# A change to a kernel

A Trainium2 kernel in Tile. Each change is traced through the code before it is run; then its result is given, and at the end why.

## The inputs

From the reference program:

~~~python
D_MODEL = 1024
BATCH = 1
SEQ = 1024
DEPTH = 1
CHUNK = 64
PLE_DIM = 256
HG_HEADS = 4
HG_DK = 128
HG_DV = (D_MODEL // 2) // HG_HEADS
HG_WIDTH = HG_HEADS * HG_DV
ML_HEADS = 4
ML_DV = (D_MODEL // 2) // ML_HEADS
ML_DQK = ML_DV // 2
ML_WIDTH = ML_HEADS * ML_DV
MIX_WIDTH = HG_WIDTH + ML_WIDTH
CONV_K = 4
D_FF = ((8 * D_MODEL + 3 * 256 - 1) // (3 * 256)) * 256
ALPHA = float((2 * DEPTH) ** 0.25)
BETA = float((8 * DEPTH) ** -0.25)
LN_EPS = 1e-5
RMS_EPS = 1e-6
ML_I_BIAS = -2.0
ML_F_BIAS_LO = 3.0
ML_F_BIAS_HI = 6.0
PROJ_SIZES = (
    HG_HEADS * HG_DK,
    HG_HEADS * HG_DK,
    HG_WIDTH,
    HG_WIDTH,
    ML_HEADS * ML_DQK,
    ML_HEADS * ML_DQK,
    ML_WIDTH,
    ML_WIDTH,
    ML_HEADS,
    ML_HEADS,
)
PROJ_WIDTH = sum(PROJ_SIZES)
kernel_name = "hymba_hgrn2_mlstm_deepnorm_block"
_first_inputs = setup_inputs
_narrow_inputs = setup_inputs
~~~

The reference program's inputs, by name, type and shape:

~~~text
x: float32 [1, 1024, 1024]
p: float32 [1, 1, 1024, 256]
w_in: float32 [1, 1024, 3592]
b_in: float32 [1, 3592]
hg_lb_logits: float32 [2, 512]
ml_conv_w: float32 [1, 4, 512]
ml_conv_b: float32 [1, 512]
hg_norm_g: float32 [1, 512]
ml_norm_g: float32 [1, 512]
w_out: float32 [1, 1024, 1024]
ln1_g: float32 [1, 1024]
ln1_b: float32 [1, 1024]
w_ffn_gate: float32 [1, 1024, 2816]
w_ffn_up: float32 [1, 1024, 2816]
w_ffn_down: float32 [1, 2816, 1024]
ln2_g: float32 [1, 1024]
ln2_b: float32 [1, 1024]
ple_w_proj: float32 [1, 256, 1024]
ple_w_gate: float32 [1, 1024, 1024]
ple_b_gate: float32 [1, 1024]
~~~

## The kernel

This version passes the check below.

~~~python
from contextlib import ExitStack
import numpy as np
import concourse.bass as bass
import concourse.tile as tile
from concourse import mybir
from concourse._compat import with_exitstack
F32 = mybir.dt.float32
F32R = mybir.dt.float32r
U8 = mybir.dt.uint8
AF = mybir.ActivationFunctionType
OP = mybir.AluOpType
AX = mybir.AxisListType
PSUM = bass.MemoryType.PSUM
DRAM = bass.MemoryType.DRAM
P = 128
S = 1024
D = 1024
NC = 8
KT = 8
DFF = 2816
NF = DFF // P
HB = 512
LEVELS = (1, 2, 4, 8, 16, 32, 64)
ALPHA = 2.0 ** 0.25
LN_EPS = 1e-5
RMS_EPS = 1e-6
NEG = -1e30
class Ctx:
    pass
@with_exitstack
def block_kernel(ctx, tc, a, out):
    g = Ctx()
    g.tc, g.nc, g.a, g.out = tc, tc.nc, a, out
    nc = tc.nc
    g.act, g.dve, g.pool, g.pe, g.sp = nc.scalar, nc.vector, nc.gpsimd, nc.tensor, nc.sync
    consts = ctx.enter_context(tc.tile_pool(name="consts", bufs=1))
    dram = ctx.enter_context(tc.tile_pool(name="dram", bufs=1, space=DRAM))
    xt = ctx.enter_context(tc.tile_pool(name="xt", bufs=4))
    mp = ctx.enter_context(tc.tile_pool(name="mp", bufs=16))
    g.hv_d = dram.tile([NC, P, 512], F32, name="hv_d")
    g.mv_d = dram.tile([NC, P, 512], F32, name="mv_d")
    g.mq_d = dram.tile([NC, P, 4, P], F32, name="mq_d")
    g.x1_d = dram.tile([NC, P, D], F32, name="x1_d")
    g.pp_d = dram.tile([NC, P, D], F32, name="pp_d")
    g.h_d = dram.tile([NF, P, S], F32, name="h_d")
    def const(name, p_=consts):
        t = p_.tile(list(a[name].shape), F32, name="c_" + name, bufs=1)
        g.sp.dma_start(t, a[name])
        return t
    def big(name):
        return xt.tile([P, KT, HB], F32R, tag="big", bufs=4, name=name)
    def mtile(name):
        return mp.tile([P, HB], F32, tag="m", bufs=16, name=name)
    def split(hi, lo, raw):
        g.act.copy(hi, raw)
        g.dve.tensor_sub(lo, raw, hi.bitcast(F32))
    def mm3(acc, lhs, rhs, first, last):
        (lh, ll), (rh, rl) = lhs, rhs
        g.pe.matmul(acc, lh, rh, start=first, stop=False)
        g.pe.matmul(acc, lh, rl, start=False, stop=False)
        g.pe.matmul(acc, ll, rh, start=False, stop=last)
    def weights(pool_, width, nraw, nhl):
        def wtile(src, n=1024):
            raw = pool_.tile([P, width], F32, name="wraw", bufs=nraw)
            g.sp.dma_start(raw[:, :n], src)
            hi = pool_.tile([P, width], F32R, name="whi", bufs=nhl)
            lo = pool_.tile([P, width], F32R, name="wlo", bufs=nhl)
            split(hi[:, :n], lo[:, :n], raw[:, :n])
            return hi, lo
        return wtile
    def bcast(nm, p_, n=D):
        t = p_.tile([P, n], F32, name="b_" + nm, bufs=1)
        g.sp.dma_start(t, bass.AP(tensor=a[nm].tensor, offset=a[nm].offset, ap=[[0, P], [1, n]]))
        return t
    g.const, g.big, g.mtile, g.split, g.mm3, g.weights, g.bcast = const, big, mtile, split, mm3, weights, bcast
    g.ident = const("ident")
    g.ln1c = const("ln1c")
    g.m8 = consts.tile([P, 8], F32)
    g.dve.memset(g.m8, -0.5)
    def ln_rows(y, p_):
        st = p_.tile([P, 2, 6], F32, name="st6")
        for s in range(2):
            g.dve.bn_stats(st[:, s], y[:, s * HB:(s + 1) * HB])
        mv = p_.tile([P, 2], F32, name="mvs")
        g.dve.bn_aggr(mv, st)
        ve = p_.tile([P, 1], F32, name="ve")
        g.dve.tensor_scalar(ve, mv[:, 1:2], LN_EPS, None, op0=OP.add)
        rs = p_.tile([P, 1], F32, name="rsd")
        g.pool.tensor_tensor(rs, ve, g.m8[:, :1], op=OP.pow)
        g.dve.tensor_scalar(y, y, mv[:, 0:1], rs, op0=OP.subtract, op1=OP.mult)
    g.ln_rows = ln_rows
    g.mix = {}
    with tc.tile_pool(name="wp", bufs=3) as wp:
        g.wp = wp
        g.wtile = weights(wp, 1056, 2, 3)
        with ExitStack() as es:
            mixers(g, es)
        with ExitStack() as es:
            out_proj(g, es)
    with ExitStack() as es:
        ffn_up(g, es)
    with ExitStack() as es:
        ffn_down(g, es)
def mixers(g, es):
    a, act, dve, pool, pe, sp = g.a, g.act, g.dve, g.pool, g.pe, g.sp
    wtile, mm3, split, mtile = g.wtile, g.mm3, g.split, g.mtile
    ident = g.ident
    kc = es.enter_context(g.tc.tile_pool(name="kc", bufs=1))
    mx = es.enter_context(g.tc.tile_pool(name="mx", bufs=2))
    ps = es.enter_context(g.tc.tile_pool(name="psA", bufs=1, space=PSUM))
    def bank(tag, shape, name):
        return ps.tile(shape, F32, tag=tag, bufs={"ft": 2, "hg": 3, "ml": 3}[tag], name=name)
    xh, xl = [], []
    for b in range(2):
        xh.append(g.big("xh"))
        xl.append(g.big("xl"))
    def load_x(k):
        for b in range(2):
            raw = mtile("xraw")
            act.dma_start(raw, a["xT"][:, k, b * HB:(b + 1) * HB])
            split(xh[b][:, k], xl[b][:, k], raw)
    mvg = [wtile(a["wt0"][:, kk], 1056) for kk in range(2)]
    gts = kc.tile([P, NC, 8], F32)
    accs = [bank(("ft", "ft", "hg", "hg", "hg", "ml", "ml", "ml")[t], [P, 512], f"tok{t}") for t in range(NC)]
    def xs(t, k):
        tt = slice((t % 4) * P, (t % 4 + 1) * P)
        return xh[t // 4][:, k, tt], xl[t // 4][:, k, tt]
    def ws(hl, k, n):
        return tuple(w[:, (k % 4) * n:(k % 4 + 1) * n] for w in hl[k // 4])
    for k in range(KT):
        load_x(k)
        for t in range(NC):
            mm3(accs[t][:, :264], xs(t, k), ws(mvg, k, 264), k == 0, k == KT - 1)
    btok = g.bcast("btok", kc, 1032)
    fbias = g.const("fbias", kc)
    lbl = g.const("lbl", kc)
    convw = g.const("convw", kc)
    convb = g.const("convb", kc)
    normg = g.const("normg", kc)
    causal = g.const("causal", kc)
    eye4 = g.const("eye4", kc)
    def stage(nm):
        return mx.tile([P, HB], F32, name="st", bufs=2)
    def put_tok(c, acc, off, n, dst):
        vs = stage("vs")
        dve.tensor_add(vs[:, :n], acc[:, :n], btok[:, off:off + n])
        if n == 264:
            dve.tensor_copy(gts[:, c], vs[:, 256:264])
        act.dma_start(dst, vs[:, 0:256])
    for t in range(NC):
        put_tok(t, accs[t], 0, 264, g.mv_d[t, :, 0:256])
    def tok_group(nm, off, dst, d0):
        hl = [wtile(a[nm][:, kk], 1024) for kk in range(2)]
        for t in range(NC):
            acc = bank("ft", [P, 512], "ft")
            for k in range(KT):
                mm3(acc[:, :256], xs(t, k), ws(hl, k, 256), k == 0, k == KT - 1)
            put_tok(t, acc, off, 256, dst[t, :, d0:d0 + 256])
    def f_tile(i, evac):
        hi, lo = (t[:, :1024].rearrange("p (k f) -> p k f", k=KT) for t in wtile(a["wf"][i]))
        for b in range(2):
            acc = bank("ft", [P, 512], "ft")
            for k in range(KT):
                mm3(acc, (hi[:, k], lo[:, k]), (xh[b][:, k], xl[b][:, k]), k == 0, k == KT - 1)
            evac(b, acc)
    tok_group("wt1", 264, g.mv_d, 256)
    sm = {}
    for nm in ("ab", "en", "u1", "cr", "lf", "ig"):
        sm[nm] = kc.tile([P, NC, 4], F32, name="gp_" + nm)
    z = gts[:, :, 4:8]
    ab, en, u1, cr = sm["ab"], sm["en"], sm["u1"], sm["cr"]
    dve.scalar_tensor_tensor(ab, z, -1.0, z, op0=OP.mult, op1=OP.max)
    act.activation(en, ab, AF.Exp, scale=-1.0)
    dve.tensor_scalar(u1, en, 1.0, None, op0=OP.add)
    act.activation(ab, u1, AF.Ln)
    dve.scalar_tensor_tensor(cr, u1, -1.0, en, op0=OP.add, op1=OP.subtract)
    dve.reciprocal(u1, u1)
    dve.tensor_mul(cr, cr, u1)
    dve.tensor_sub(ab, ab, cr)
    dve.scalar_tensor_tensor(sm["lf"], z, 0.0, ab, op0=OP.min, op1=OP.subtract)
    dve.tensor_copy(sm["ig"], gts[:, :, 0:4])
    nfb = kc.tile([P, 4], F32)
    dve.tensor_scalar(nfb, fbias[:, 0:4], -1.0, None, op0=OP.mult)
    lb = kc.tile([P, 4], F32)
    omlb = kc.tile([P, 4], F32)
    le = kc.tile([P, 4, 2], F32)
    lm = kc.tile([P, 4], F32)
    dve.tensor_max(lm, lbl[:, :, 0], lbl[:, :, 1])
    for r in range(2):
        dve.tensor_sub(le[:, :, r], lbl[:, :, r], lm)
    act.activation(le, le, AF.Exp)
    dve.tensor_add(lm, le[:, :, 0], le[:, :, 1])
    dve.reciprocal(lm, lm)
    dve.tensor_mul(lb, le[:, :, 0], lm)
    dve.tensor_mul(omlb, le[:, :, 1], lm)
    for j in range(4):
        up = mx.tile([P, 3 + S], F32, name="upad", bufs=1)
        dve.memset(up[:, 0:3], 0.0)
        def conv_evac(b, acc):
            act.activation(up[:, 3 + b * HB:3 + (b + 1) * HB], acc, AF.Identity,
                           bias=fbias[:, 8 + j:9 + j], scale=1.0)
            r = stage("st")
            s0 = b * HB
            dve.tensor_scalar(r, up[:, s0:s0 + HB], convw[:, j, 0:1], convb[:, j:j + 1], op0=OP.mult, op1=OP.add)
            for k in range(1, 4):
                dve.scalar_tensor_tensor(r, up[:, s0 + k:s0 + k + HB], convw[:, j, k:k + 1], r,
                                         op0=OP.mult, op1=OP.add)
            act.activation(r, r, AF.Silu)
            act.dma_start(g.mq_d[4 * b:4 * b + 4, :, j].rearrange("c p t -> p c t"),
                          r.rearrange("p (c t) -> p c t", c=4))
        f_tile(8 + j, conv_evac)
    def staged(nm, n=512):
        t = g.wp.tile([P, 1056], F32, name="wraw", bufs=2)
        sp.dma_start(t[:, :n], a[nm].rearrange("p h t -> p (h t)"))
        return t[:, :n].rearrange("p (h t) -> p h t", t=P)
    sel = kc.tile([P, 2, P], F32R)
    selr = staged("sel")
    dve.tensor_copy(sel, selr[:, 0:2])
    lhsD = [kc.tile([P, P], F32R, name=f"lhsD{i}") for i in range(2)]
    wrow = [kc.tile([P, P], F32R, name=f"wrow{i}") for i in range(2)]
    for i in range(2):
        dve.tensor_copy(lhsD[i], selr[:, 2])
        dve.tensor_copy(wrow[i], selr[:, 3])
    ind = staged("ind")
    rhsD = [kc.tile([P, 4, P], F32R, name="rhsD0")] * 2
    dve.tensor_copy(rhsD[0], ind)
    rcol = [kc.tile([64, P], F32, name=f"rcol{i}") for i in range(2)]
    for i in range(2):
        dve.memset(rcol[i], 0.0)
    lvl = kc.tile([P, 7, 256], U8)
    for l0, l1 in ((0, 4), (4, 7)):
        n = (l1 - l0) * 256
        raw = g.wp.tile([P, 1056], F32, name="wraw", bufs=2)
        rv = raw[:, :n].rearrange("p (l t) -> p l t", t=256)
        sp.dma_start(rv, a["lvl"][:, l0:l1])
        dve.tensor_copy(lvl[:, l0:l1], rv)
    ones_row = kc.tile([4, P], F32)
    dve.memset(ones_row, 1.0)
    Cst = kc.tile([P, 2, 129], F32)
    dve.memset(Cst, 0.0)
    mst = [kc.tile([4, 1], F32, name=f"mst{i}") for i in range(2)]
    dve.memset(mst[0], 0.0)
    mixT = g.mix
    for k in (4, 5, 6, 7, 0, 1, 2, 3):
        for b in range(2):
            mixT[k, b] = mtile(f"mix{k}")
    def rms(tag, views, scale_r):
        sq = mx.tile([P, 4, P], F32, name="sq", bufs=1)
        for sl, v in views:
            act.activation(sq[:, sl], v, AF.Square)
        ss = mx.tile([P, 4], F32, name="ss" + tag)
        dve.tensor_reduce(ss, sq, axis=AX.X, op=OP.add)
        if scale_r is not None:
            dve.tensor_mul(ss, ss, scale_r)
            dve.tensor_mul(ss, ss, scale_r)
        dve.tensor_scalar(ss, ss, 1.0 / P, RMS_EPS, op0=OP.mult, op1=OP.add)
        rs = mx.tile([P, 4], F32, name="rs" + tag)
        pool.tensor_tensor(rs, ss, g.m8[:, :4], op=OP.pow)
        if scale_r is not None:
            dve.tensor_mul(rs, rs, scale_r)
        on = mx.tile([P, 4, P], F32, name="on" + tag, bufs=1)
        for sl, v in views:
            n = len(range(4)[sl])
            dve.tensor_mul(on[:, sl], v, rs[:, sl][:, :, None].to_broadcast([P, n, P]))
        return on
    def mlstm(c):
        i = c % 2
        qk = mx.tile([P, 4, P], F32, name="mqk")
        sp.dma_start(qk, g.mq_d[c])
        v = mx.tile([P, 4, 129], F32, name="mv")
        sp.dma_start(v[:, :, 0:P], g.mv_d[c].rearrange("p (h d) -> p h d", h=4))
        dve.memset(v[:, :, P:P + 1], 1.0)
        pg = bank("ml", [P, 2, P], "pg")
        pe.transpose(pg[0:4, 0], sm["ig"][:, c], ident)
        pe.transpose(pg[0:4, 1], sm["lf"][:, c], ident)
        mprev, mnew = mst[i], mst[1 - i]
        def row(nm, dt=F32, bufs=1):
            return mx.tile([4, P], dt, name=nm, bufs=bufs)
        gg = row("g")
        dve.tensor_tensor_scan(gg, ones_row, pg[0:4, 1], 0.0, op0=OP.mult, op1=OP.add)
        ar = row("ar")
        dve.tensor_sub(ar, pg[0:4, 0], gg)
        M = row("M")
        dve.tensor_tensor_scan(M, ar, ar, mprev, op0=OP.max, op1=OP.max)
        dve.tensor_add(mnew, gg[:, P - 1:P], M[:, P - 1:P])
        nme = mx.tile([4, 1], F32, name="nme")
        dve.tensor_scalar(nme, M[:, P - 1:P], -1.0, None, op0=OP.mult)
        mt = row("mt")
        dve.tensor_add(mt, gg, M)
        act.activation(rcol[i][32:36], mt, AF.Exp, scale=-1.0)
        act.activation(rcol[i][0:4], ar, AF.Exp, bias=nme, scale=1.0)
        wi = row("wi")
        act.activation(wi, M, AF.Exp, bias=mprev, scale=-1.0)
        mh = row("mh", F32R)
        dve.tensor_scalar(mh, M, -1.0, None, op0=OP.mult)
        ml = row("ml")
        dve.scalar_tensor_tensor(ml, M, -1.0, mh.bitcast(F32), op0=OP.mult, op1=OP.subtract)
        eb = eye4[0:4, :, None].to_broadcast([4, 4, P])
        dve.tensor_mul(rhsD[i][0:4], mh.bitcast(F32)[:, None, :].to_broadcast([4, 4, P]), eb)
        dve.tensor_mul(rhsD[i][32:36], ml[:, None, :].to_broadcast([4, 4, P]), eb)
        ah = row("ah", F32R)
        dve.tensor_copy(ah, ar)
        dve.tensor_copy(lhsD[i][64:68], ah.bitcast(F32))
        dve.tensor_sub(lhsD[i][96:100], ar, ah.bitcast(F32))
        wh = row("wh", F32R)
        dve.tensor_copy(wh, wi)
        dve.tensor_copy(wrow[i][0:4], wh.bitcast(F32))
        dve.tensor_sub(wrow[i][32:36], wi, wh.bitcast(F32))
        pc = bank("ml", [P, 64], "pc")
        pe.transpose(pc, rcol[i], ident[0:64, 0:64])
        cols = mx.tile([P, 64], F32, name="cols")
        act.copy(cols, pc)
        pw = bank("ml", [P, 2, P], "pw")
        for p in range(2):
            pe.matmul(pw[:, p], sel[:, p], wrow[i], start=True, stop=True)
        qw = mx.tile([P, 2, P], F32, name="qw", bufs=1)
        dve.scalar_tensor_tensor(qw, qk[:, 0:2], 0.125, pw, op0=OP.mult, op1=OP.mult)
        wold = mx.tile([P, 2], F32, name="wold")
        dve.tensor_copy(wold, pw[:, :, P - 1])
        pd = bank("ml", [P, 4, P], "pd")
        pe.matmul(pd, lhsD[i], rhsD[i], start=True, stop=True)
        E = mx.tile([P, 4, P], F32, name="E")
        dve.tensor_tensor(E, pd, causal[:, None, :].to_broadcast([P, 4, P]), op=OP.min)
        act.activation(E, E, AF.Exp)
        for q in range(2):
            pr = slice(64 * q, 64 * q + 64)
            pq = bank("ml", [P, 2, P], "pq")
            for p in range(2):
                pe.matmul(pq[:, p], qk[pr, 2 + p], qk[pr, p], start=True, stop=True)
            Eq = E[:, q::2]
            dve.scalar_tensor_tensor(Eq, pq, 0.125, Eq, op0=OP.mult, op1=OP.mult)
        pk = bank("ml", [P, 2, P], "pk")
        for p in range(2):
            pe.transpose(pk[:, p], qk[:, 2 + p], ident)
        kws = mx.tile([P, 4, 64], F32, name="kws", bufs=1)
        dve.tensor_mul(kws, pk.rearrange("p a (b d) -> p (a b) d", b=2),
                       cols[:, 0:4, None].to_broadcast([P, 4, 64]))
        views = []
        den = mx.tile([P, 4], F32, name="den")
        for q in range(2):
            pr = slice(64 * q, 64 * q + 64)
            pn = bank("ml", [P, 2, 129], "pn")
            for p in range(2):
                pe.matmul(pn[:, p], E[:, 2 * p + q], v[:, 2 * p + q], start=True, stop=c == 0)
                if c:
                    pe.matmul(pn[:, p], qw[pr, p], Cst[pr, p], start=False, stop=True)
            dn = den[:, q::2]
            dve.tensor_max(dn, pn[:, :, P], cols[:, 32 + q:36:2])
            dve.scalar_tensor_tensor(dn, pn[:, :, P], -1.0, dn, op0=OP.mult, op1=OP.max)
            views.append((slice(q, 4, 2), pn[:, :, 0:P]))
        dve.reciprocal(den, den)
        if c < NC - 1:
            pst = bank("ml", [P, 2, 129], "pst")
            for h in range(4):
                pe.matmul(pst[64 * (h % 2):64 * (h % 2) + 64, h // 2], kws[:, h], v[:, h], start=True, stop=True)
            for p in range(2):
                dve.scalar_tensor_tensor(Cst[:, p], Cst[:, p], wold[:, p:p + 1], pst[:, p], op0=OP.mult, op1=OP.add)
        on = rms("m", views, den)
        pt = bank("ml", [P, 4, P], "pt")
        for h in range(4):
            pe.transpose(pt[:, h], on[:, h], ident)
        tt = slice((c % 4) * P, (c % 4 + 1) * P)
        for h in range(4):
            act.copy(mixT[4 + h, c // 4][:, tt], pt[:, h])
    for c in range(NC):
        mlstm(c)
    def hf_tile(h):
        r = []
        def evac(b, acc):
            f = mx.tile([P, HB], F32, name="f")
            k = mx.tile([P, HB], F32, name="k")
            act.activation(f, acc, AF.Sigmoid, bias=fbias[:, h:h + 1], scale=1.0)
            act.activation(k, acc, AF.Sigmoid, bias=nfb[:, h:h + 1], scale=-1.0)
            dve.tensor_scalar(f, f, omlb[:, h:h + 1], lb[:, h:h + 1], op0=OP.mult, op1=OP.add)
            dve.tensor_scalar(k, k, omlb[:, h:h + 1], None, op0=OP.mult)
            r.append((f, k))
        f_tile(h, evac)
        return r
    def hq_tile(h):
        r = []
        def evac(b, acc):
            q = mx.tile([P, HB], F32, name="q")
            act.activation(q, acc, AF.Silu, bias=fbias[:, 4 + h:5 + h], scale=1.0)
            r.append(q)
        f_tile(4 + h, evac)
        return r
    state = {}
    def hgrn(h, b, q, k, f):
        v = mx.tile([P, 4, P], F32, name="hv")
        sp.dma_start(v, g.hv_d[4 * b:4 * b + 4, :, h * P:(h + 1) * P].rearrange("c p d -> p c d"))
        q, k, f = (t.rearrange("p (c t) -> p c t", c=4) for t in (q, k, f))
        A = mx.tile([P, 4, P], F32, name="A")
        pd = bank("hg", [P, 4, P], "sc")
        for c in range(4):
            pe.matmul(pd[:, c], k[:, c], q[:, c], start=True, stop=True)
        dve.tensor_mul(A, pd, ident[:, None, :].to_broadcast([P, 4, P]))
        dve.tensor_mul(q, q, f)
        tot = f.rearrange("p c t -> p (c t)")
        for li, L in enumerate(LEVELS):
            pd = bank("hg", [P, 4, P], "sc")
            n = 2 * L
            if L == 64:
                for c in range(4):
                    pe.matmul(pd[0:64, c, 0:64], k[:, c, 0:64], q[:, c, 64:128], start=True, stop=True)
                act.copy(A[0:64, :, 64:128], pd[0:64, :, 0:64])
            else:
                for c in range(4):
                    pe.matmul(pd[:, c], k[:, c], q[:, c], start=True, stop=True)
                vw = lambda t: t.rearrange("p h (b n) -> p (h b) n", n=n)[:, :, L:n]
                dve.copy_predicated(vw(A), lvl[:, li].rearrange("p (b l) -> p b l", l=L), vw(pd))
            nb = 256 // L
            tv = tot.rearrange("p (b two) -> p b two", two=2)
            qv = q.rearrange("p h (b n) -> p (h b) n", n=n)[:, :, L:n]
            kv = k.rearrange("p h (b n) -> p (h b) n", n=n)[:, :, 0:L]
            dve.tensor_mul(qv, qv, tv[:, :, 0:1].to_broadcast([P, nb, L]))
            dve.tensor_mul(kv, kv, tv[:, :, 1:2].to_broadcast([P, nb, L]))
            nt = mx.tile([P, nb], F32, name=f"tot{L}", bufs=1 if L < 64 else 2)
            dve.tensor_mul(nt, tv[:, :, 0], tv[:, :, 1])
            tot = nt
        pk = bank("hg", [P, 4, P], "pkt")
        for c in range(4):
            pe.transpose(pk[:, c], k[:, c], ident)
        kt = mx.tile([P, 4, P], F32, name="kt", bufs=1)
        act.copy(kt, pk)
        pst = bank("hg", [P, 4, P], "hst")
        for c in range(4):
            pe.matmul(pst[:, c], kt[:, c], v[:, c], start=True, stop=True)
        Sn = mx.tile([P, 4, P], F32, name="Sn", bufs=2)
        for c in range(4):
            prev = Sn[:, c - 1] if c else state.get(h)
            if prev is None:
                dve.tensor_copy(Sn[:, c], pst[:, c])
            else:
                dve.scalar_tensor_tensor(Sn[:, c], prev, tot[:, c:c + 1], pst[:, c], op0=OP.mult, op1=OP.add)
        po = bank("hg", [P, 4, P], "po")
        for c in range(4):
            prev = Sn[:, c - 1] if c else state.get(h)
            pe.matmul(po[:, c], A[:, c], v[:, c], start=True, stop=prev is None)
            if prev is not None:
                pe.matmul(po[:, c], q[:, c], prev, start=False, stop=True)
        state[h] = Sn[:, 3]
        on = rms("h", [(slice(0, 4), po)], None)
        pt = bank("hg", [P, 4, P], "pt")
        for c in range(4):
            pe.transpose(pt[:, c], on[:, c], ident)
        act.copy(mixT[h, b], pt.rearrange("p c t -> p (c t)"))
    def head(h):
        fk = hf_tile(h)
        qs = hq_tile(h)
        for b in range(2):
            hgrn(h, b, qs[b], fk[b][1], fk[b][0])
    for hp in range(2):
        tok_group(f"wt{2 + hp}", 520 + 256 * hp, g.hv_d, 256 * hp)
        head(2 * hp)
        head(2 * hp + 1)
    for j in (4, 5, 6, 7, 0, 1, 2, 3):
        def gate_evac(b, acc):
            r = stage("st")
            act.activation(r, acc, AF.Silu if j < 4 else AF.Sigmoid, bias=fbias[:, 12 + j:13 + j], scale=1.0)
            m = mixT[j, b]
            dve.scalar_tensor_tensor(m, m, normg[:, j:j + 1], r, op0=OP.mult, op1=OP.mult)
        f_tile(12 + j, gate_evac)
KORD = (4, 5, 6, 7, 0, 1, 2, 3)
def out_proj(g, es):
    a, act, dve, pool, pe, sp = g.a, g.act, g.dve, g.pool, g.pe, g.sp
    wtile, mm3, split = g.wtile, g.mm3, g.split
    lnp = es.enter_context(g.tc.tile_pool(name="lnp", bufs=2))
    ps = es.enter_context(g.tc.tile_pool(name="psB", bufs=1, space=PSUM))
    ln1g, ln1b = g.bcast("ln1g", lnp), g.bcast("ln1b", lnp)
    g.x1T = {}
    def acc_bank(name):
        return ps.tile([P, 512], F32, tag="wo", bufs=6, name=name)
    def w_out(b):
        mh, ml = g.big("mixh"), g.big("mixl")
        for k in KORD:
            split(mh[:, k], ml[:, k], g.mix[k, b])
        ys = [lnp.tile([P, D], F32, name="y", bufs=5) for _ in range(4)]
        for t in range(4):
            act.dma_start(ys[t], a["x"][(4 * b + t) * P:(4 * b + t + 1) * P])
        for s in range(2):
            accs = [acc_bank(f"wo{t}") for t in range(4)]
            for i, k in enumerate(KORD):
                if i % 2 == 0:
                    hi, lo = wtile(a["wo"][s, k // 2])
                ks = slice((k % 2) * HB, (k % 2 + 1) * HB)
                for t in range(4):
                    tt = slice(t * P, (t + 1) * P)
                    mm3(accs[t], (mh[:, k, tt], ml[:, k, tt]), (hi[:, ks], lo[:, ks]), i == 0, i == KT - 1)
            for t in range(4):
                hs = slice(s * HB, (s + 1) * HB)
                dve.scalar_tensor_tensor(ys[t][:, hs], ys[t][:, hs], ALPHA, accs[t], op0=OP.mult, op1=OP.add)
        for t in range(4):
            g.ln_rows(ys[t], lnp)
        for k in range(KT):
            pt = ps.tile([P, 4, P], F32, tag="pt", bufs=2, name="pt")
            for t in range(4):
                pe.transpose(pt[:, t], ys[t][:, k * P:(k + 1) * P], g.ident)
            g.x1T[k, b] = g.mtile(f"x1T{k}")
            act.activation(g.x1T[k, b], pt.rearrange("p c t -> p (c t)"), AF.Identity,
                           bias=g.ln1c[:, 1, k:k + 1], scale=g.ln1c[:, 0, k:k + 1])
        for t in range(4):
            dve.tensor_mul(ys[t], ys[t], ln1g)
            dve.tensor_add(ys[t], ys[t], ln1b)
            act.dma_start(g.x1_d[4 * b + t], ys[t])
    for b in range(2):
        w_out(b)
    wpp = [wtile(a["wpp"][s]) for s in range(2)]
    for b in range(2):
        ph, pl = (t[:, :1024].rearrange("p (k t) -> p k t", k=2) for t in wtile(a["pT"][b]))
        for t in range(4):
            tt = slice(t * P, (t + 1) * P)
            for s in range(2):
                pp = acc_bank("pp")
                for k in range(2):
                    ks = slice(k * HB, (k + 1) * HB)
                    mm3(pp, (ph[:, k, tt], pl[:, k, tt]), tuple(w[:, ks] for w in wpp[s]), k == 0, k == 1)
                r = lnp.tile([P, HB], F32, name="ppo")
                act.copy(r, pp)
                act.dma_start(g.pp_d[4 * b + t, :, s * HB:(s + 1) * HB], r)
def ffn_up(g, es):
    a, act, dve, pool, pe, sp = g.a, g.act, g.dve, g.pool, g.pe, g.sp
    cb = es.enter_context(g.tc.tile_pool(name="cb", bufs=3))
    fw = es.enter_context(g.tc.tile_pool(name="fw", bufs=4))
    ps = es.enter_context(g.tc.tile_pool(name="psC", bufs=2, space=PSUM))
    x = g.x1T
    def summed(name):
        return fw.tile([P, HB], F32, tag="ws", bufs=3, name=name)
    def combo(t, terms):
        for k in range(4):
            (k0, b0), op = terms[0], None
            raw = x[k0 + k, b0]
            if len(terms) > 1:
                (k1, b1), op = terms[1]
                raw = summed("xs")
                dve.tensor_tensor(raw, x[k0 + k, b0], x[k1 + k, b1], op=op)
            g.split(t[:, k], t[:, 4 + k], raw)
        return t
    def cbt(name):
        return cb.tile([P, KT, HB], F32R, tag="cb", bufs=3, name=name)
    ADD, SUB = OP.add, OP.subtract
    XA = combo(g.big("XA"), [(0, 0)])
    XB = combo(g.big("XB"), [(0, 0), ((4, 0), ADD)])
    XC = combo(g.big("XC"), [(4, 1)])
    XD = combo(g.big("XD"), [(0, 1), ((4, 1), ADD)])
    XE = combo(cbt("XE"), [(0, 0), ((4, 1), ADD)])
    XF = combo(cbt("XF"), [(0, 1), ((0, 0), SUB)])
    XG = combo(cbt("XG"), [(4, 0), ((4, 1), SUB)])
    def product(name, wa, wb, op, xc):
        raw = wa
        if wb is not None:
            raw = summed("wsum")
            dve.tensor_tensor(raw, wa, wb, op=op)
        hi = fw.tile([P, 4, P], F32R, name="fhi", bufs=8)
        lo = fw.tile([P, 4, P], F32R, name="flo", bufs=8)
        g.split(hi.rearrange("p k f -> p (k f)"), lo.rearrange("p k f -> p (k f)"), raw)
        acc = ps.tile([P, HB], F32, tag="q", bufs=8, name=name)
        for k in range(4):
            g.mm3(acc, (hi[:, k], lo[:, k]), (xc[:, k], xc[:, 4 + k]), k == 0, k == 3)
        return acc
    def keep(acc, name):
        t = fw.tile([P, HB], F32, tag="S", bufs=3, name=name)
        act.copy(t, acc)
        return t
    for f in range(NF):
        G = fw.tile([P, 1024], F32, name="wG", bufs=2)
        sp.dma_start(G, a["wg"][f])
        U = fw.tile([P, 1024], F32, name="wU", bufs=2)
        sp.dma_start(U, a["wu"][f])
        g0, g1, u0, u1 = G[:, 0:HB], G[:, HB:], U[:, 0:HB], U[:, HB:]
        s3 = keep(product("m3", u0, u1, SUB, XA), "s3")
        m5 = product("m5", u1, None, None, XB)
        c12 = g.mtile("c12")
        dve.tensor_add(c12, m5, s3)
        s2 = keep(product("m2", g0, None, None, XD), "s2")
        d = g.mtile("d")
        pool.tensor_sub(d, s3, s2)
        m4 = product("m4", g1, g0, SUB, XC)
        c21 = g.mtile("c21")
        dve.tensor_add(c21, m4, s2)
        sil1 = g.mtile("sil1")
        act.activation(sil1, c21, AF.Silu)
        s1 = keep(product("m1", g0, u1, ADD, XE), "s1")
        pool.tensor_add(d, d, s1)
        w = g.mtile("w")
        pool.tensor_sub(w, c21, c12)
        dve.tensor_add(w, w, d)
        m6 = product("m6", g0, u0, ADD, XF)
        h1 = g.mtile("h1")
        dve.tensor_add(h1, m6, d)
        dve.tensor_mul(h1, h1, sil1)
        act.dma_start(g.h_d[f, :, HB:], h1)
        m7 = product("m7", g1, u1, ADD, XG)
        sil0 = g.mtile("sil0")
        dve.tensor_add(sil0, m7, w)
        act.activation(sil0, sil0, AF.Silu)
        dve.tensor_mul(sil0, sil0, c12)
        act.dma_start(g.h_d[f, :, 0:HB], sil0)
def ffn_down(g, es):
    a, act, dve, pool, pe, sp = g.a, g.act, g.dve, g.pool, g.pe, g.sp
    mm3, split = g.mm3, g.split
    wd = es.enter_context(g.tc.tile_pool(name="wd", bufs=3))
    fp = es.enter_context(g.tc.tile_pool(name="fp", bufs=2))
    ps = es.enter_context(g.tc.tile_pool(name="psD", bufs=1, space=PSUM))
    wtile = g.weights(wd, 1024, 3, 3)
    ln2g, ln2b, pleb = (g.bcast(n, fp) for n in ("ln2g", "ln2b", "pleb"))
    def acc_bank(name):
        return ps.tile([P, 512], F32, tag="dn", bufs=6, name=name)
    def down(b):
        ys = [fp.tile([P, D], F32, name="y", bufs=8) for _ in range(4)]
        for t in range(4):
            act.dma_start(ys[t], g.x1_d[4 * b + t])
        for s in range(2):
            accs = [acc_bank(f"dn{t}") for t in range(4)]
            for f in range(NF):
                if f % 2 == 0:
                    hi, lo = wtile(a["wd"][s, f // 2])
                ks = slice((f % 2) * HB, (f % 2 + 1) * HB)
                hr = g.mtile("hr")
                sp.dma_start(hr, g.h_d[f, :, b * HB:(b + 1) * HB])
                hh = fp.tile([P, HB], F32R, name="hh", bufs=3)
                hl = fp.tile([P, HB], F32R, name="hl", bufs=3)
                split(hh, hl, hr)
                for t in range(4):
                    tt = slice(t * P, (t + 1) * P)
                    mm3(accs[t], (hh[:, tt], hl[:, tt]), (hi[:, ks], lo[:, ks]), f == 0, f == NF - 1)
            for t in range(4):
                ss = slice(s * HB, (s + 1) * HB)
                dve.scalar_tensor_tensor(ys[t][:, ss], ys[t][:, ss], ALPHA, accs[t], op0=OP.mult, op1=OP.add)
        x2h, x2l = g.big("x2h"), g.big("x2l")
        for t in range(4):
            tt = slice(t * P, (t + 1) * P)
            g.ln_rows(ys[t], fp)
            dve.tensor_mul(ys[t], ys[t], ln2g)
            dve.tensor_add(ys[t], ys[t], ln2b)
            for j in range(2):
                pt = ps.tile([P, 4, P], F32, tag="pt", bufs=2, name="pt")
                for q in range(4):
                    pe.transpose(pt[:, q], ys[t][:, (4 * j + q) * P:(4 * j + q + 1) * P], g.ident)
                js = slice(4 * j, 4 * j + 4)
                split(x2h[:, js, tt], x2l[:, js, tt], pt)
        return ys, x2h, x2l
    def ple(b, ys, x2h, x2l):
        for s in range(2):
            ss = slice(s * HB, (s + 1) * HB)
            w4 = None
            accs = [acc_bank(f"pg{t}") for t in range(4)]
            for k in range(KT):
                if k % 2 == 0:
                    hi, lo = wtile(a["wpg"][s, k // 2])
                ks = slice((k % 2) * HB, (k % 2 + 1) * HB)
                for t in range(4):
                    tt = slice(t * P, (t + 1) * P)
                    mm3(accs[t], (x2h[:, k, tt], x2l[:, k, tt]), (hi[:, ks], lo[:, ks]), k == 0, k == KT - 1)
            for t in range(4):
                pp = g.mtile("pp")
                sp.dma_start(pp, g.pp_d[4 * b + t, :, ss])
                zg = fp.tile([P, HB], F32, name="zg")
                dve.tensor_add(zg, accs[t], pleb[:, ss])
                act.activation(zg, zg, AF.Sigmoid)
                dve.tensor_mul(zg, zg, pp)
                o = fp.tile([P, HB], F32, name="o")
                dve.tensor_add(o, zg, ys[t][:, ss])
                act.dma_start(g.out[(4 * b + t) * P:(4 * b + t + 1) * P, ss], o)
    parts = [down(b) for b in range(2)]
    for b in range(2):
        ple(b, *parts[b])
def _layout(inputs):
    i = {k: np.asarray(v) for k, v in inputs.items()}
    c = np.ascontiguousarray
    w = i["w_in"][0]
    bi = i["b_in"][0]
    HQ, HF, HV, HG, MQ, MK, MV, MO, GT = 0, 512, 1024, 1536, 2048, 2304, 2560, 3072, 3584
    cols = [HF + 128 * h for h in range(4)] + [HQ + 128 * h for h in range(4)]
    cols += [MQ, MQ + 128, MK, MK + 128]
    cols += [HG + 128 * h for h in range(4)] + [MO + 128 * h for h in range(4)]
    def ftile(m, c0):
        return m[:, c0:c0 + P].reshape(-1, P, P).transpose(1, 0, 2).reshape(P, -1)
    def tokw(m):
        n = m.shape[1]
        return c(m.reshape(2, 4, P, n).transpose(2, 0, 1, 3).reshape(P, 2, 4 * n))
    def halves(m):
        kk = m.shape[0] // 256
        return c(m.reshape(kk, 2, P, 2, HB).transpose(3, 0, 2, 1, 4).reshape(2, kk, P, 2 * HB))
    toks = [np.concatenate([w[:, MV:MV + 256], w[:, GT:GT + 8]], 1)]
    toks += [w[:, o:o + 256] for o in (MV + 256, HV, HV + 256)]
    r = {}
    r["x"] = i["x"][0]
    r["xT"] = c(i["x"][0].T.reshape(KT, P, S).transpose(1, 0, 2))
    r["pT"] = c(i["p"][0, 0].T.reshape(2, P, 2, HB).transpose(2, 1, 0, 3).reshape(2, P, 2 * HB))
    r["wf"] = c(np.stack([ftile(w, k) for k in cols]))
    for n, t in enumerate(toks):
        r[f"wt{n}"] = tokw(t)
    r["btok"] = c(np.concatenate([bi[MV:MV + 256], bi[GT:GT + 8], bi[MV + 256:MV + 512], bi[HV:HV + 512]]))
    r["fbias"] = c(np.stack([bi[k:k + P] for k in cols], 1))
    r["lbl"] = c(i["hg_lb_logits"].reshape(2, 4, P).transpose(2, 1, 0))
    r["convw"] = c(i["ml_conv_w"][0].reshape(4, 4, P).transpose(2, 1, 0))
    r["convb"] = c(i["ml_conv_b"][0].reshape(4, P).T)
    r["normg"] = c(np.concatenate([i["hg_norm_g"][0].reshape(4, P), i["ml_norm_g"][0].reshape(4, P)]).T)
    r["ln1c"] = c(np.stack([i["ln1_g"][0].reshape(KT, P).T, i["ln1_b"][0].reshape(KT, P).T], 1))
    r["wo"] = halves(i["w_out"][0])
    r["wg"] = c(np.stack([ftile(i["w_ffn_gate"][0], f * P) for f in range(NF)]))
    r["wu"] = c(np.stack([ftile(i["w_ffn_up"][0], f * P) for f in range(NF)]))
    r["wd"] = halves(i["w_ffn_down"][0])
    r["wpp"] = halves(i["ple_w_proj"][0])[:, 0]
    r["wpg"] = halves(i["ple_w_gate"][0])
    for nm, k in (("ln1g", "ln1_g"), ("ln1b", "ln1_b"), ("ln2g", "ln2_g"), ("ln2b", "ln2_b"), ("pleb", "ple_b_gate")):
        r[nm] = c(i[k][0])
    return r
def _shape_constants():
    r = {}
    r["ident"] = np.eye(P, dtype=np.float32)
    s = np.arange(P)
    lvl = np.zeros((P, 7, 4, 64), np.float32)
    for li, L in enumerate(LEVELS):
        tsec = s[(s // L) % 2 == 1]
        m = (s[:, None] // (2 * L) == tsec[None] // (2 * L)) & ((s[:, None] // L) % 2 == 0)
        lvl[:, li] = m[:, None, :]
    r["lvl"] = lvl.reshape(P, 7, 256)
    r["causal"] = np.where(s[:, None] <= s[None], 0.0, NEG).astype(np.float32)
    eye4 = np.zeros((P, 4), np.float32)
    eye4[:4] = np.eye(4)
    r["eye4"] = eye4
    sel = np.zeros((P, 4, P), np.float32)
    for p in range(2):
        for q in range(2):
            for base in (0, 32):
                sel[base + 2 * p + q, p, 64 * q:64 * q + 64] = 1.0
    sel[0:4, 2] = 1.0
    sel[32:36, 2] = 1.0
    r["sel"] = sel
    ind = np.zeros((P, 4, P), np.float32)
    for h in range(4):
        ind[64 + h, h] = 1.0
        ind[96 + h, h] = 1.0
    r["ind"] = ind
    return r
def kernel(**inputs):
    import concourse.bacc as bacc
    from concourse.bass_utils import run_bass_kernel_spmd as run
    nc = bacc.Bacc("TRN2", target_bir_lowering=False, num_devices=1)
    arrays = {**_layout(inputs), **_shape_constants()}
    args = {}
    feed = {}
    for name, v in arrays.items():
        v = np.ascontiguousarray(v)
        feed["in_" + name] = v
        args[name] = nc.dram_tensor("in_" + name, v.shape, mybir.dt.from_np(v.dtype), kind="ExternalInput").ap()
    out = nc.dram_tensor("out_0", (S, D), F32, kind="ExternalOutput").ap()
    with tile.TileContext(nc) as tc:
        block_kernel(tc, args, out)
    r = run(nc, [feed], core_ids=[0])
    return r.results[0]["out_0"].reshape(1, S, D)
~~~

## The check

Each version is built for the chip and then run in the instruction-level simulator with its race detector on. The run must end, and the outputs must be finite and agree with the reference within bounds. A version can fail by a data race, a semaphore race, a deadlock, NaN or inf, wrong values, a read of memory that it has not written, or a refusal by the build. The simulator fills memory that was never written with NaN and refuses most reads of bytes that still belong to an earlier tile. Tile gives a tile its slot at its first write; tiles of one tag take their slots in the order in which the code first writes them, while other ready work may be reordered; a deadlock over slots is found when the kernel is built.

## Change 1, to the kernel above

~~~diff
--- before.py
+++ after.py
@@ -63,8 +63,8 @@
         def wtile(src, n=1024):
             raw = pool_.tile([P, width], F32, name="wraw", bufs=nraw)
             g.sp.dma_start(raw[:, :n], src)
-            hi = pool_.tile([P, width], F32R, name="whi", bufs=nhl)
-            lo = pool_.tile([P, width], F32R, name="wlo", bufs=nhl)
+            hl = pool_.tile([P, 2, width], F32R, name="whl", bufs=nhl)
+            hi, lo = hl[:, 0], hl[:, 1]
             split(hi[:, :n], lo[:, :n], raw[:, :n])
             return hi, lo
         return wtile
@@ -90,7 +90,7 @@
         g.dve.tensor_scalar(y, y, mv[:, 0:1], rs, op0=OP.subtract, op1=OP.mult)
     g.ln_rows = ln_rows
     g.mix = {}
-    with tc.tile_pool(name="wp", bufs=3) as wp:
+    with tc.tile_pool(reuse_waits="tile", name="wp", bufs=3) as wp:
         g.wp = wp
         g.wtile = weights(wp, 1056, 2, 3)
         with ExitStack() as es:
@@ -105,11 +105,11 @@
     a, act, dve, pool, pe, sp = g.a, g.act, g.dve, g.pool, g.pe, g.sp
     wtile, mm3, split, mtile = g.wtile, g.mm3, g.split, g.mtile
     ident = g.ident
-    kc = es.enter_context(g.tc.tile_pool(name="kc", bufs=1))
-    mx = es.enter_context(g.tc.tile_pool(name="mx", bufs=2))
-    ps = es.enter_context(g.tc.tile_pool(name="psA", bufs=1, space=PSUM))
+    kc = es.enter_context(g.tc.tile_pool(reuse_waits="tile", name="kc", bufs=1))
+    mx = es.enter_context(g.tc.tile_pool(reuse_waits="tile", name="mx", bufs=2))
+    ps = es.enter_context(g.tc.tile_pool(reuse_waits="tile", name="psA", bufs=1, space=PSUM))
     def bank(tag, shape, name):
-        return ps.tile(shape, F32, tag=tag, bufs={"ft": 2, "hg": 3, "ml": 3}[tag], name=name)
+        return ps.tile(shape, F32, tag=tag, bufs={"ft": 2, "gt": 1, "hg": 3, "ml": 2}[tag], name=name)
     xh, xl = [], []
     for b in range(2):
         xh.append(g.big("xh"))
@@ -121,7 +121,7 @@
             split(xh[b][:, k], xl[b][:, k], raw)
     mvg = [wtile(a["wt0"][:, kk], 1056) for kk in range(2)]
     gts = kc.tile([P, NC, 8], F32)
-    accs = [bank(("ft", "ft", "hg", "hg", "hg", "ml", "ml", "ml")[t], [P, 512], f"tok{t}") for t in range(NC)]
+    accs = [bank(("ft", "ft", "gt", "hg", "hg", "hg", "ml", "ml")[t], [P, 512], f"tok{t}") for t in range(NC)]
     def xs(t, k):
         tt = slice((t % 4) * P, (t % 4 + 1) * P)
         return xh[t // 4][:, k, tt], xl[t // 4][:, k, tt]
@@ -131,7 +131,11 @@
         load_x(k)
         for t in range(NC):
             mm3(accs[t][:, :264], xs(t, k), ws(mvg, k, 264), k == 0, k == KT - 1)
-    btok = g.bcast("btok", kc, 1032)
+    btok = kc.tile([P, 520], F32)
+    def load_btok(off, n):
+        src = a["btok"]
+        sp.dma_start(btok[:, :n], bass.AP(tensor=src.tensor, offset=src.offset + off, ap=[[0, P], [1, n]]))
+    load_btok(0, 520)
     fbias = g.const("fbias", kc)
     lbl = g.const("lbl", kc)
     convw = g.const("convw", kc)
@@ -156,10 +160,10 @@
             for k in range(KT):
                 mm3(acc[:, :256], xs(t, k), ws(hl, k, 256), k == 0, k == KT - 1)
             put_tok(t, acc, off, 256, dst[t, :, d0:d0 + 256])
-    def f_tile(i, evac):
+    def f_tile(i, evac, tag="ft"):
         hi, lo = (t[:, :1024].rearrange("p (k f) -> p k f", k=KT) for t in wtile(a["wf"][i]))
         for b in range(2):
-            acc = bank("ft", [P, 512], "ft")
+            acc = bank(tag, [P, 512], tag)
             for k in range(KT):
                 mm3(acc, (hi[:, k], lo[:, k]), (xh[b][:, k], xl[b][:, k]), k == 0, k == KT - 1)
             evac(b, acc)
@@ -193,17 +197,18 @@
     dve.reciprocal(lm, lm)
     dve.tensor_mul(lb, le[:, :, 0], lm)
     dve.tensor_mul(omlb, le[:, :, 1], lm)
+    up = kc.tile([P, 3 + HB], F32, name="upad")
     for j in range(4):
-        up = mx.tile([P, 3 + S], F32, name="upad", bufs=1)
-        dve.memset(up[:, 0:3], 0.0)
         def conv_evac(b, acc):
-            act.activation(up[:, 3 + b * HB:3 + (b + 1) * HB], acc, AF.Identity,
-                           bias=fbias[:, 8 + j:9 + j], scale=1.0)
+            if b == 0:
+                dve.memset(up[:, 0:3], 0.0)
+            else:
+                dve.tensor_copy(up[:, 0:3], up[:, HB:HB + 3])
+            act.activation(up[:, 3:3 + HB], acc, AF.Identity, bias=fbias[:, 8 + j:9 + j], scale=1.0)
             r = stage("st")
-            s0 = b * HB
-            dve.tensor_scalar(r, up[:, s0:s0 + HB], convw[:, j, 0:1], convb[:, j:j + 1], op0=OP.mult, op1=OP.add)
+            dve.tensor_scalar(r, up[:, 0:HB], convw[:, j, 0:1], convb[:, j:j + 1], op0=OP.mult, op1=OP.add)
             for k in range(1, 4):
-                dve.scalar_tensor_tensor(r, up[:, s0 + k:s0 + k + HB], convw[:, j, k:k + 1], r,
+                dve.scalar_tensor_tensor(r, up[:, k:k + HB], convw[:, j, k:k + 1], r,
                                          op0=OP.mult, op1=OP.add)
             act.activation(r, r, AF.Silu)
             act.dma_start(g.mq_d[4 * b:4 * b + 4, :, j].rearrange("c p t -> p c t"),
@@ -368,7 +373,7 @@
         r = []
         def evac(b, acc):
             f = mx.tile([P, HB], F32, name="f")
-            k = mx.tile([P, HB], F32, name="k")
+            k = mx.tile([P, HB], F32, name="k", bufs=3)
             act.activation(f, acc, AF.Sigmoid, bias=fbias[:, h:h + 1], scale=1.0)
             act.activation(k, acc, AF.Sigmoid, bias=nfb[:, h:h + 1], scale=-1.0)
             dve.tensor_scalar(f, f, omlb[:, h:h + 1], lb[:, h:h + 1], op0=OP.mult, op1=OP.add)
@@ -379,7 +384,7 @@
     def hq_tile(h):
         r = []
         def evac(b, acc):
-            q = mx.tile([P, HB], F32, name="q")
+            q = mx.tile([P, HB], F32, name="q", bufs=3)
             act.activation(q, acc, AF.Silu, bias=fbias[:, 4 + h:5 + h], scale=1.0)
             r.append(q)
         f_tile(4 + h, evac)
@@ -449,24 +454,37 @@
         qs = hq_tile(h)
         for b in range(2):
             hgrn(h, b, qs[b], fk[b][1], fk[b][0])
+    load_btok(520, 512)
     for hp in range(2):
-        tok_group(f"wt{2 + hp}", 520 + 256 * hp, g.hv_d, 256 * hp)
+        tok_group(f"wt{2 + hp}", 256 * hp, g.hv_d, 256 * hp)
         head(2 * hp)
         head(2 * hp + 1)
+    for s in range(2):
+        pw = wtile(a["wpp"][s])
+        for b in range(2):
+            ph, pl = (t[:, :1024].rearrange("p (k t) -> p k t", k=2) for t in wtile(a["pT"][b]))
+            for t in range(4):
+                tt = slice(t * P, (t + 1) * P)
+                pp = bank("gt", [P, 512], "pp")
+                for k in range(2):
+                    ks = slice(k * HB, (k + 1) * HB)
+                    mm3(pp, (ph[:, k, tt], pl[:, k, tt]), tuple(w[:, ks] for w in pw), k == 0, k == 1)
+                r = stage("ppo")
+                act.copy(r, pp)
+                act.dma_start(g.pp_d[4 * b + t, :, s * HB:(s + 1) * HB], r)
     for j in (4, 5, 6, 7, 0, 1, 2, 3):
         def gate_evac(b, acc):
             r = stage("st")
             act.activation(r, acc, AF.Silu if j < 4 else AF.Sigmoid, bias=fbias[:, 12 + j:13 + j], scale=1.0)
             m = mixT[j, b]
             dve.scalar_tensor_tensor(m, m, normg[:, j:j + 1], r, op0=OP.mult, op1=OP.mult)
-        f_tile(12 + j, gate_evac)
+        f_tile(12 + j, gate_evac, "gt")
 KORD = (4, 5, 6, 7, 0, 1, 2, 3)
 def out_proj(g, es):
     a, act, dve, pool, pe, sp = g.a, g.act, g.dve, g.pool, g.pe, g.sp
     wtile, mm3, split = g.wtile, g.mm3, g.split
-    lnp = es.enter_context(g.tc.tile_pool(name="lnp", bufs=2))
-    ps = es.enter_context(g.tc.tile_pool(name="psB", bufs=1, space=PSUM))
-    ln1g, ln1b = g.bcast("ln1g", lnp), g.bcast("ln1b", lnp)
+    lnp = es.enter_context(g.tc.tile_pool(reuse_waits="tile", name="lnp", bufs=2))
+    ps = es.enter_context(g.tc.tile_pool(reuse_waits="tile", name="psB", bufs=1, space=PSUM))
     g.x1T = {}
     def acc_bank(name):
         return ps.tile([P, 512], F32, tag="wo", bufs=6, name=name)
@@ -474,7 +492,7 @@
         mh, ml = g.big("mixh"), g.big("mixl")
         for k in KORD:
             split(mh[:, k], ml[:, k], g.mix[k, b])
-        ys = [lnp.tile([P, D], F32, name="y", bufs=5) for _ in range(4)]
+        ys = [lnp.tile([P, D], F32, name="y", bufs=4) for _ in range(4)]
         for t in range(4):
             act.dma_start(ys[t], a["x"][(4 * b + t) * P:(4 * b + t + 1) * P])
         for s in range(2):
@@ -499,52 +517,39 @@
             act.activation(g.x1T[k, b], pt.rearrange("p c t -> p (c t)"), AF.Identity,
                            bias=g.ln1c[:, 1, k:k + 1], scale=g.ln1c[:, 0, k:k + 1])
         for t in range(4):
-            dve.tensor_mul(ys[t], ys[t], ln1g)
-            dve.tensor_add(ys[t], ys[t], ln1b)
             act.dma_start(g.x1_d[4 * b + t], ys[t])
-    for b in range(2):
-        w_out(b)
-    wpp = [wtile(a["wpp"][s]) for s in range(2)]
-    for b in range(2):
-        ph, pl = (t[:, :1024].rearrange("p (k t) -> p k t", k=2) for t in wtile(a["pT"][b]))
-        for t in range(4):
-            tt = slice(t * P, (t + 1) * P)
-            for s in range(2):
-                pp = acc_bank("pp")
-                for k in range(2):
-                    ks = slice(k * HB, (k + 1) * HB)
-                    mm3(pp, (ph[:, k, tt], pl[:, k, tt]), tuple(w[:, ks] for w in wpp[s]), k == 0, k == 1)
-                r = lnp.tile([P, HB], F32, name="ppo")
-                act.copy(r, pp)
-                act.dma_start(g.pp_d[4 * b + t, :, s * HB:(s + 1) * HB], r)
+    w_out(0)
+    g.XA = x_combo(g, g.big("XA"), [(0, 0)], dve)
+    g.XB = x_combo(g, g.big("XB"), [(0, 0), ((4, 0), OP.add)], dve)
+    w_out(1)
+def x_combo(g, t, terms, eng):
+    for k in range(4):
+        k0, b0 = terms[0]
+        raw = g.x1T[k0 + k, b0]
+        if len(terms) > 1:
+            (k1, b1), op = terms[1]
+            raw = g.mtile("xs")
+            eng.tensor_tensor(raw, g.x1T[k0 + k, b0], g.x1T[k1 + k, b1], op=op)
+        g.split(t[:, k], t[:, 4 + k], raw)
+    return t
 def ffn_up(g, es):
     a, act, dve, pool, pe, sp = g.a, g.act, g.dve, g.pool, g.pe, g.sp
-    cb = es.enter_context(g.tc.tile_pool(name="cb", bufs=3))
-    fw = es.enter_context(g.tc.tile_pool(name="fw", bufs=4))
-    ps = es.enter_context(g.tc.tile_pool(name="psC", bufs=2, space=PSUM))
-    x = g.x1T
+    cb = es.enter_context(g.tc.tile_pool(reuse_waits="tile", name="cb", bufs=3))
+    fs = es.enter_context(g.tc.tile_pool(reuse_waits="tile", name="fs", bufs=3))
+    fw = es.enter_context(g.tc.tile_pool(reuse_waits="tile", name="fw", bufs=4))
+    ps = es.enter_context(g.tc.tile_pool(reuse_waits="tile", name="psC", bufs=2, space=PSUM))
     def summed(name):
         return fw.tile([P, HB], F32, tag="ws", bufs=3, name=name)
-    def combo(t, terms):
-        for k in range(4):
-            (k0, b0), op = terms[0], None
-            raw = x[k0 + k, b0]
-            if len(terms) > 1:
-                (k1, b1), op = terms[1]
-                raw = summed("xs")
-                dve.tensor_tensor(raw, x[k0 + k, b0], x[k1 + k, b1], op=op)
-            g.split(t[:, k], t[:, 4 + k], raw)
-        return t
+    combo = lambda t, terms, eng: x_combo(g, t, terms, eng)
     def cbt(name):
         return cb.tile([P, KT, HB], F32R, tag="cb", bufs=3, name=name)
     ADD, SUB = OP.add, OP.subtract
-    XA = combo(g.big("XA"), [(0, 0)])
-    XB = combo(g.big("XB"), [(0, 0), ((4, 0), ADD)])
-    XC = combo(g.big("XC"), [(4, 1)])
-    XD = combo(g.big("XD"), [(0, 1), ((4, 1), ADD)])
-    XE = combo(cbt("XE"), [(0, 0), ((4, 1), ADD)])
-    XF = combo(cbt("XF"), [(0, 1), ((0, 0), SUB)])
-    XG = combo(cbt("XG"), [(4, 0), ((4, 1), SUB)])
+    XA, XB = g.XA, g.XB
+    XD = combo(g.big("XD"), [(0, 1), ((4, 1), ADD)], dve)
+    XC = combo(g.big("XC"), [(4, 1)], dve)
+    XE = combo(cbt("XE"), [(0, 0), ((4, 1), ADD)], pool)
+    XF = combo(cbt("XF"), [(0, 1), ((0, 0), SUB)], dve)
+    XG = combo(cbt("XG"), [(4, 0), ((4, 1), SUB)], pool)
     def product(name, wa, wb, op, xc):
         raw = wa
         if wb is not None:
@@ -558,7 +563,7 @@
             g.mm3(acc, (hi[:, k], lo[:, k]), (xc[:, k], xc[:, 4 + k]), k == 0, k == 3)
         return acc
     def keep(acc, name):
-        t = fw.tile([P, HB], F32, tag="S", bufs=3, name=name)
+        t = fs.tile([P, HB], F32, tag="S", bufs=3, name=name)
         act.copy(t, acc)
         return t
     for f in range(NF):
@@ -598,17 +603,22 @@
 def ffn_down(g, es):
     a, act, dve, pool, pe, sp = g.a, g.act, g.dve, g.pool, g.pe, g.sp
     mm3, split = g.mm3, g.split
-    wd = es.enter_context(g.tc.tile_pool(name="wd", bufs=3))
-    fp = es.enter_context(g.tc.tile_pool(name="fp", bufs=2))
-    ps = es.enter_context(g.tc.tile_pool(name="psD", bufs=1, space=PSUM))
+    wd = es.enter_context(g.tc.tile_pool(reuse_waits="tile", name="wd", bufs=3))
+    fp = es.enter_context(g.tc.tile_pool(reuse_waits="tile", name="fp", bufs=2))
+    ps = es.enter_context(g.tc.tile_pool(reuse_waits="tile", name="psD", bufs=1, space=PSUM))
     wtile = g.weights(wd, 1024, 3, 3)
     ln2g, ln2b, pleb = (g.bcast(n, fp) for n in ("ln2g", "ln2b", "pleb"))
+    ln1g, ln1b = (g.bcast(n, fp) for n in ("ln1g", "ln1b"))
+    for r in (ln1g, ln1b):
+        dve.tensor_scalar(r, r, ALPHA, None, op0=OP.mult)
     def acc_bank(name):
         return ps.tile([P, 512], F32, tag="dn", bufs=6, name=name)
     def down(b):
         ys = [fp.tile([P, D], F32, name="y", bufs=8) for _ in range(4)]
         for t in range(4):
             act.dma_start(ys[t], g.x1_d[4 * b + t])
+            dve.tensor_mul(ys[t], ys[t], ln1g)
+            dve.tensor_add(ys[t], ys[t], ln1b)
         for s in range(2):
             accs = [acc_bank(f"dn{t}") for t in range(4)]
             for f in range(NF):
@@ -625,7 +635,7 @@
                     mm3(accs[t], (hh[:, tt], hl[:, tt]), (hi[:, ks], lo[:, ks]), f == 0, f == NF - 1)
             for t in range(4):
                 ss = slice(s * HB, (s + 1) * HB)
-                dve.scalar_tensor_tensor(ys[t][:, ss], ys[t][:, ss], ALPHA, accs[t], op0=OP.mult, op1=OP.add)
+                dve.tensor_add(ys[t][:, ss], ys[t][:, ss], accs[t])
         x2h, x2l = g.big("x2h"), g.big("x2l")
         for t in range(4):
             tt = slice(t * P, (t + 1) * P)
~~~

### Trace

1. The hunks in order.
- `wtile`: `whi`/`wlo` merge into one tile `whl` [P,2,width], `bufs=nhl`.
- `reuse_waits="tile"` on most pools.
- psA tags: ft 2, gt 1, hg 3, ml 2 (ml was 3); `accs` retagged.
- `btok` shrinks to [P,520], loaded twice.
- `f_tile` takes a tag; `up` becomes one [P,515] tile in `kc`.
- `k`, `q` get `bufs=3`.
- The `pp` projection moves into `mixers` on tag gt; gates use gt.
- `out_proj`: `y` bufs 4, ln1 affine removed, XA/XB built after `w_out(0)`, `xs` taken from tag "m".
- `ffn_up`: new pool `fs`, XE/XG sums on GpSimd.
- `ffn_down`: ALPHA folded into `ln1g`, `ln1b`.

2. PSUM total and `accs`. 2+1+3+2 = 8 banks. The tuple asks for ft twice, gt once, hg three times, ml twice, which matches the counts, so all eight accumulators can be live together. Each is released after its `put_tok`.

3. Tag ml with two slots, chunk c=0. The tiles in write order are pg, pc, pw, pd, pq0, pq1, pk, pn0, pn1, pst, pt.
- pg is read by the scan into `gg` and by `dve.tensor_sub(ar, pg[0:4, 0], gg)`; neither needs a later bank.
- pc is read by `act.copy(cols, pc)`; pw by the `qw` and `wold` lines; pd by the `min` into `E`.
- pq0 and pq1 are each read by their own `scalar_tensor_tensor(Eq, pq, ...)`; pk by the `kws` multiply.
Up to pk, each tile frees without waiting for a later one.

4. pn0 and pn1. Each is read by the two `dn` lines, and then `views.append((slice(q, 4, 2), pn[:, :, 0:P]))` keeps both for `rms("m", views, den)`. Both slots are now held until `rms` finishes with them. With `c < NC - 1`, `pst = bank("ml", ...)` is written next and needs a third slot. Question: can `rms` run before pst, freeing a slot?

5. Data dependencies of `rms`. It reads the pn views, `den`, `g.m8`, and writes `sq`, `ssm`, `rsm`, `onm`. `den` comes from pn0, pn1 and `cols`, then `dve.reciprocal(den, den)`. None of these depends on pst or on the updated `Cst`. The slots `sq` and `onm` (bufs 1) wait on the previous chunk's readers only. Ready work of other tags may be reordered, so the Square activations, the reduce, the `pow` and `dve.tensor_mul(on[:, sl], v, ...)` can be placed ahead of the pst matmuls. After the first `on` multiply pn0 is released and pst takes its slot; after the second, pn1 frees and pt follows. Tag order pst, then pt holds. The `Cst` update waits on pst and on the pn matmuls reading `Cst[pr, p]`, which are already done. For c=7 there is no pst, and pt waits on the same `on` multiplies whose result it transposes. No cycle forms in ml.

6. Tag "big" (4 slots). xh0, xl0, xh1, xl1 free after the last gate `f_tile`. `w_out(0)` takes mixh, mixl; they free after its matmuls. XA and XB take two slots and stay live through `ffn_up`. `w_out(1)` takes the two remaining. XD and XC then need those two, freed when the `w_out(1)` matmuls end. Four live at most.

7. Tag "m" (16 slots). The 16 `mix` tiles fill it. The splits in `w_out(0)` release the eight `mix[k,0]`; x1T[k,0] for k=0..7 take those eight. Live: 8 x1T[·,0] plus 8 mix[·,1] = 16. XA has one term, so `raw = g.x1T[k0 + k, b0]` and no new tile. XB has two terms: `raw = g.mtile("xs")` needs a 17th slot. Question: what frees one?

8. The x1T[·,0] tiles are still read by XE, XF, XG, whose `xs` tiles come later in tag m, so they do not free. The mix[k,1] tiles free only at `split(mh[:, k], ml[:, k], g.mix[k, b])` in `w_out(1)`, which writes mixh and mixl of tag big. Tiles of one tag are first written in code order, and the big order is XA, XB, mixh1, mixl1. XB's first write is `g.split(t[:, k], t[:, 4 + k], raw)` at k=0, which reads the first `xs`. The chain: `xs` needs an m slot; a slot needs a mix[k,1] release; the release needs `dve.tensor_sub(lo, raw, ...)` into mixl1 and `act.copy` into mixh1; mixh1's first write comes after XB's first write; XB's first write needs `xs`. The cycle closes.

9. Recount of the live m tiles at that point, since the finding rests on 16. The `xraw` tiles were split and released early in `mixers`. `mixT` allocates 8 keys × 2 halves = 16. The mix[k,0] last readers are the splits in `w_out(0)`. x1T[k,0] is written eight times at `g.x1T[k, b] = g.mtile(f"x1T{k}")`. After XA, x1T[0..3,0] still await XB, XE and XF; x1T[4..7,0] await XB and XG. No tile among the 16 can be released before `xs` exists. The old `combo` took `xs` from `summed`, tag ws in `fw`, and so never drew on tag m here. The count stands.

10. A second shortage, were the first passed. After `w_out(1)` all 16 x1T tiles would be live. XD comes first in big order and needs `xs` again. x1T[·,0] still serve XE, XF, XG; x1T[0..3,1] serve XD and XF; x1T[4..7,1] serve XD, XE, XG. Every remaining last reader writes an `xs` tile of tag m, so this point also has no free slot, independent of the big order.

11. Remaining places, briefly.
- `whl`, 3 slots: in the `pp` loop, pw0, pT0, pT1 are live, then pw1 takes pw0's slot once its matmuls end; enough.
- `btok`: offsets 0..264 and 264..520 lie within the first load; after `load_btok(520, 512)` offsets 0 and 256 read the HV biases. Tile orders the reload after the earlier reads.
- `up`: for b=1, columns 512..514 hold the last three values of half 0, and the copy into `up[:, 0:3]` is written before the activation overwrites them.
- ALPHA·(y·g+b) = y·(αg)+αb, and x1T used the pre-affine rows with `ln1c`; values agree.
- GpSimd's sums read and write SBUF only, which is legal.
- The definition of `reuse_waits` is not printed; nothing here rests on it.

12. Weighing. The ml reduction closes through reordering of `rms`. The m-tag shortage at XB (step 8) is certain on every schedule, and step 10 repeats it with no reliance on the big order. A slot deadlock is found at build, ahead of any simulated fault. A space refusal from the larger `k`, `q` and the two added broadcast tiles is possible but is not summed here. The forecast is a deadlock over tag "m" slots.

Verdict before the run: it deadlocks (chance of passing: 4 in 100).

### Result

The version deadlocked.

~~~text
DeadlockException: Deadlock detected!
Tile fhi_5584 (needed by I-5586, InstTensorCopy from kernel.py::55) is waiting for a slot of tag 'fhi' (without tag= or offset=, a tile's tag is its name) of pool 'fw' (bufs=8); all of that tag's slots are held by fhi_5405, fhi_5424, fhi_5443, fhi_5466, fhi_5489, fhi_5514, fhi_5537, fhi_5565.
Tile wG_5879 (needed by I-5880, InstDMACopy from kernel.py::571) is waiting for a slot of tag 'wG' (without tag= or offset=, a tile's tag is its name) of pool 'fw' (bufs=2); all of that tag's slots are held by wG_5559, wG_5719.
Tile wU_5881 (needed by I-5882, InstDMACopy from kernel.py::573) is waiting for a slot of tag 'wU' (without tag= or offset=, a tile's tag is its name) of pool 'fw' (bufs=2); all of that tag's slots are held by wU_5561, wU_5721.
Tile wsum_5695 (needed by I-5696, InstTensorTensor from kernel.py::557) is waiting for a slot of tag 'ws' of pool 'fw' (bufs=3); all of that tag's slots are held by wsum_5624, wsum_5647, wsum_5672.
Tile whl_5052 (needed by I-5053, InstTensorCopy from kernel.py::55) is waiting for a slot of tag 'whl' (without tag= or offset=, a tile's tag is its name) of pool 'wp' (bufs=3); all of that tag's slots are held by whl_4965, whl_4994, whl_5023.
Tile wraw_5116 (needed by I-5117, InstDMACopy from kernel.py::65) is waiting for a slot of tag 'wraw' (without tag= or offset=, a tile's tag is its name) of pool 'wp' (bufs=2); all of that tag's slots are held by wraw_5050, wraw_5087.
Tile xs_4917 (needed by I-4918, InstTensorTensor from kernel.py::532) is waiting for a slot of tag 'm' of pool 'mp' (bufs=16); all of that tag's slots are held by mix0_1017, mix1_1019, mix2_1021, mix3_1023, mix4_1009, mix5_1011, mix6_1013, mix7_1015, x1T0_4852, x1T1_4859, x1T2_4866, x1T3_4873, x1T4_4880, x1T5_4887, x1T6_4894, x1T7_4901.
If the tiles on a line above must be live at the same time, raise bufs= for their tag or give some of them another tag.
  line 759, in kernel: with tile.TileContext(nc) as tc:
~~~

## Trying a fix

Steps 8 and 10 found it: `xs_4917` waits on tag m (`bufs=16`), held by eight `mix` and eight `x1T` tiles. The other waiting lines likely follow from this. The sums need slots outside `mp`, both between the `w_out` calls and in `ffn_up`.

~~~diff
--- before.py
+++ after.py
@@ -520,8 +520,10 @@
             act.dma_start(g.x1_d[4 * b + t], ys[t])
     w_out(0)
-    g.XA = x_combo(g, g.big("XA"), [(0, 0)], dve)
-    g.XB = x_combo(g, g.big("XB"), [(0, 0), ((4, 0), OP.add)], dve)
+    def xsum(name):
+        return lnp.tile([P, HB], F32, tag="xs", bufs=2, name=name)
+    g.XA = x_combo(g, g.big("XA"), [(0, 0)], dve, xsum)
+    g.XB = x_combo(g, g.big("XB"), [(0, 0), ((4, 0), OP.add)], dve, xsum)
     w_out(1)
-def x_combo(g, t, terms, eng):
+def x_combo(g, t, terms, eng, tmp):
     for k in range(4):
         k0, b0 = terms[0]
@@ -529,5 +531,5 @@
         if len(terms) > 1:
             (k1, b1), op = terms[1]
-            raw = g.mtile("xs")
+            raw = tmp("xs")
             eng.tensor_tensor(raw, g.x1T[k0 + k, b0], g.x1T[k1 + k, b1], op=op)
         g.split(t[:, k], t[:, 4 + k], raw)
@@ -541,5 +543,5 @@
     def summed(name):
         return fw.tile([P, HB], F32, tag="ws", bufs=3, name=name)
-    combo = lambda t, terms, eng: x_combo(g, t, terms, eng)
+    combo = lambda t, terms, eng: x_combo(g, t, terms, eng, summed)
     def cbt(name):
         return cb.tile([P, KT, HB], F32R, tag="cb", bufs=3, name=name)
~~~

Each sum is released after its split, so two `lnp` slots carry XB and the three `ws` slots carry XD to XG; no m slot is needed. XB can then be written before the second `mixh`. The new tag costs 4 KiB per partition in `lnp`, which lost 16 KiB of other tiles; `fw` keeps its size. The first m tiles of the product loop wait for the last sums. What remains is a fault that the deadlock hid, in the reused addresses or the values. Chance of passing: 88 in 100.

The patched version passed the check.

The patched version passed, though not on a chip. The patch cures the fault: the sums get slots outside `mp`, and every hoist of the change stays, for 4 KiB per partition in `lnp`. "The sums need slots outside `mp`" is too strong: more slots for tag "m" would serve as well if they fit, and for XB so would releasing `mix[k,1]` before its sums. The `summed` hunk was not run alone. "likely follow" was a guess; no such wait remains.

## Why change 1 failed

Tile's ordering rule, given with the check, decides the case: tiles of one tag are first written in code order. A release that needs a later "big" tile therefore cannot serve the sum that the first write of an earlier "big" tile reads. The original kernel built all its sums in `ffn_up`, after both `w_out` calls, and drew them from `summed`, tag "ws", so no sum waited for a slot of tag "m".

On a chip. The build stops while the instructions are being ordered, so no program exists and nothing reaches a chip.

The trace in hindsight. Steps 7 to 9 decided it. Step 10 holds one omission. "x1T[·,0] still serve XE, XF, XG; ... x1T[4..7,1] serve XD, XE, XG" omits XC, which reads x1T[4..7,1]. "Every remaining last reader writes an `xs` tile" is true even so: XE and XG read those tiles after XC, and the last readers of all 16 x1T tiles are the sums of XF and XG. That shortage stands by the code; it was not run alone, and the patched version avoids it through `summed`. The patched version keeps ml at two slots and the larger tiles, which settles step 5 and the space doubt of step 12. Step 11 names the wrong `whl` slot: pT0's readers end with the b=0 matmuls, before pw0's, so pw1 need not wait for pw0; three slots suffice either way. The unprinted `reuse_waits` carried no weight.

To carry over. When a temporary moves into a shared tag, or work is hoisted between two phases, count that tag's live tiles at the new first write, and check whether some slot can be released without a tile that must come after that write, in the same tag's order or through another tag's.
